# A change to a kernel

A Trainium2 kernel in raw Bass. Each change is traced through the code before it is run; then its result is given, and at the end why.

## The inputs

From the reference program:

~~~python
D_MODEL = 1024
BATCH = 1
SEQ = 128
DEPTH = 1
DEC_BATCH = 1
DEC_SEQ = 2048
PAST_LEN = 256
GRID_W = 64
CONV_W = 256
CONV_K = 3
RWKV_HEADS = 8
RWKV_HEAD = 64
RWKV_W = RWKV_HEADS * RWKV_HEAD
LORA_DECAY = 64
LORA_A = 64
LORA_GATE = 128
N_DIR = 2
GN_EPS = 64e-5
SGU_GROUPS = 4
SGU_W = 256
SGU_GROUP_W = SGU_W // SGU_GROUPS
CHUNK = 128
N_BRANCH = 3
IN_SIZES = (CONV_W, CONV_W, CONV_W,
            RWKV_W, RWKV_W, RWKV_W,
            N_DIR * LORA_DECAY, N_DIR * LORA_A, LORA_GATE,
            SGU_W, SGU_W,
            N_BRANCH * D_MODEL)
IN_OFFSETS = tuple(np.cumsum(IN_SIZES)[:-1].tolist())
IN_COLS = sum(IN_SIZES)
N_EXPERTS = 16
N_GROUPS = 4
GROUP_SIZE = N_EXPERTS // N_GROUPS
TOP_K = 2
D_EXPERT = 256
MOE_BLOCK = 128
NORM_EPS = 1e-6
N_MOD = 6
kernel_name = "hybrid_flow_conv_rwkv7_sgu_moe_step"
~~~

The reference program's inputs, by name, type and shape:

~~~text
x_prompt: float32 [1, 128, 1024]
x_sample: float32 [1, 2048, 1024]
state_rwkv: float32 [1, 1, 2, 8, 64, 64]
c: float32 [1, 1024]
c_ctx: float32 [1024]
norm1_g: float32 [1, 1024]
norm2_g: float32 [1, 1024]
final_g: float32 [1024]
ada_w: float32 [1, 1024, 6144]
ada_b: float32 [1, 6144]
w_in: float32 [1, 1024, 6272]
conv_w: float32 [1, 3, 256]
rwkv_w0: float32 [1, 2, 512]
rwkv_w2: float32 [1, 2, 64, 512]
rwkv_a0: float32 [1, 2, 512]
rwkv_a2: float32 [1, 2, 64, 512]
rwkv_g2: float32 [1, 128, 512]
rwkv_k_k: float32 [1, 512]
rwkv_k_a: float32 [1, 512]
rwkv_r_k: float32 [1, 8, 64]
rwkv_lnx_w: float32 [1, 512]
rwkv_lnx_b: float32 [1, 512]
sgu_ln_g: float32 [1, 256]
sgu_ln_b: float32 [1, 256]
sgu_ws: float32 [1, 4, 128, 128]
sgu_bs: float32 [1, 4, 128]
proj_conv: float32 [1, 256, 1024]
proj_rwkv: float32 [1, 512, 1024]
proj_sgu: float32 [1, 256, 1024]
w_out: float32 [1, 1024, 1024]
router_w: float32 [1024, 16]
router_b: float32 [16]
exp_w1: float32 [1, 16, 1024, 256]
exp_w3: float32 [1, 16, 1024, 256]
exp_w2: float32 [1, 16, 256, 1024]
~~~

## The kernel

This version passes the check below. Parts that the changes do not touch are left out, as marked.

~~~python
from contextlib import ExitStack
import numpy as np
import concourse.bass as bass
from concourse import mybir
F32 = mybir.dt.float32
U32, I32 = mybir.dt.uint32, mybir.dt.int32
ALU = mybir.AluOpType
ACT = mybir.ActivationFunctionType
X_AXIS = mybir.AxisListType.X
P = 128
D = 1024
KD = D // P
NT = 17
LAT = 16
H, N = 8, 64
W = H * N
# ... lines 17 to 23 left out
CWLO, CALO, CGLO, CSU, CSV, CGATE = 2304, 2432, 2560, 2688, 2944, 3200
# ... lines 25 to 29 left out
NCONST = 12
# ... lines 31 to 36 left out
WSLOTS = 4
EARLY = 3
def shape_constants():
    i = np.arange(P)
    r, c = i[:, None], i[None, :]
    m = np.zeros((NCONST, P, P), np.float32)
# ... lines 43 to 63 left out
def after(e, sem, t, per=1):
    e.wait_ge(sem, t * per + per)
def freed(e, sem, t, per=1):
    if not (isinstance(t, int) and t == 0):
        e.wait_ge(sem, t * per)
def over_tiles(e, step):
    for t in range(2):
        step(t, t, 0, 3)
    with e.Fori(1, LAT // 2 - 1) as j:
        step(j * 2, 0, j, 3)
        step(j * 2 + 1, 1, j, 3)
    for t in range(LAT - 2, NT):
        step(t, t % 2, t // 2, LAT - t)
class Sems:
    def __init__(self, nc, ctx):
        self.nc, self.taken = nc, []
        ctx.callback(self.clear)
# ... lines 81 to 83 left out
    def clear(self):
        self.nc.clear_and_free_semaphores(self.taken)
        self.nc.all_engine_barrier()
def load_front(e, io, scr, K, t, d):
    a, own = scr["A"][bass.ds(t, 1)], scr[f"D{d}"][bass.ds(t, 1)]
# ... lines 89 to 94 stand in the diff
            return ctx.enter_context(nc.sbuf_tensor(name, shape, F32))
        sem = Sems(nc, ctx)
        ps = ctx.enter_context(nc.psum_tensor("a_ps", [P, 8, 512], F32))
        ident = K["ident"][:, :]
        win = K["front"][:, :].rearrange("p (k n) -> p k n", k=KD)
        lw = sb("a_lora_w", [P, W])
        la = sb("a_lora_a", [P, W])
        lg = sb("a_lora_g", [P, W])
        prm = sb("a_prm", [P, 7, W])
# ... lines 104 to 108 left out
        X = [sb(f"a_x{b}", [P, D]) for b in range(2)]
        Xn = sb("a_xn", [P, D])
        hT = [sb(f"a_hT{b}", [P, KD, P]) for b in range(2)]
# ... lines 112 to 122 left out
        shared = sb("a_shared", [P, 16 * W])
        cw = [shared[:, 8 * W * i:8 * W * (i + 1)].rearrange("p (k n) -> p k n", k=KD) for i in range(2)]
        Ks, kk0, ksq, m1 = (shared[:, W * i:W * (i + 1)] for i in range(4))
# ... lines 126 to 133 left out
        ag = [sb(f"a_ag{d}", [P, W]) for d in range(2)]
        am = sb("a_am", [P, W])
        rsum = sb("a_rsum", [P, W])
        rk8 = sb("a_rk8", [P, H])
        lxb = sb("a_lxb", [P, W])
        oA = shared[:, 4 * W:7 * W].rearrange("p (k n) -> p k n", k=3)
        oD = [shared[:, (7 + 3 * d) * W:(10 + 3 * d) * W].rearrange("p (k n) -> p k n", k=3) for d in range(2)]
        oO = shared[:, 13 * W:15 * W].rearrange("p (k n) -> p k n", k=2)
        tw = [oD[d][:, 2, :] for d in range(2)]
        ta = ag
        oC = shared[:, 15 * W:16 * W].rearrange("p (k n) -> p k n", k=4)
# ... lines 145 to 150 left out
        spare = [hT[1][0:2, 0:4, :], hT[1][0:2, 4:8, :]]
# ... lines 152 to 155 left out
        s = {n: sem("a_" + n) for n in (
# ... lines 157 to 159 left out
            "k_ok", "r_ok", "v_ok", "sv_ok", "kk0_ok", "ksq_ok", "n2_ok", "st_ok", "mv_ok", "var_ok", "sq_ok",
# ... lines 161 to 166 left out
        ada_in = [sem(f"a_ada_in{i}") for i in range(2)]
        GROUPS = {"F1": ((CWLO, CSU),), "K": ((CK, CV),), "SV": ((CSV, CGATE),), "F2": ((CC, CR),),
                  "F3": ((CB, CC), (CSU, CSV)), "R": ((CR, CK),), "V": ((CV, CWLO),)}
        win_in = {name: sem("a_win_in_" + name) for name in GROUPS}
        x_in = [sem(f"a_x_in{b}") for b in range(2)]
        st_h = [sem(f"a_st_h{b}") for b in range(2)]
        def tile_of(ap, t):
            return ap[bass.ds(t, 1)].rearrange("a p n -> (a p) n")
        with nc.Block() as block:
            @block.sync
            def _(sp):
# ... lines 178 to 180 left out
                w_v = io["w_in"].rearrange("(k p) n -> p k n", p=P)
                def load_ada(n):
                    sp.dma_start(cw[n % 2], ada[:, :, n * 512:(n + 1) * 512]).then_inc(ada_in[n % 2], 16)
                def load_group(name):
                    for lo, hi in GROUPS[name]:
                        sp.dma_start(win[:, :, lo:hi], w_v[:, :, lo:hi]).then_inc(win_in[name], 16)
                def load_late(c):
                    at = 2 * D + c * P
                    sp.dma_start(aw[:, :, :], ada[:, :, bass.ds(at, P)]).then_inc(s["aw_in"], 16)
                sp.dma_start(K["ident"][:, :], io["consts"][:, IDENT, :]).then_inc(s["ident_in"], 16)
                sp.dma_start(crow, io["c_all"].rearrange("v (k p) -> (v k) p", p=P)).then_inc(s["c_in"], 16)
                sp.dma_start(prow[0:16, :], io["ada_b"][0:2 * D].rearrange("(k p) -> k p", p=P)).then_inc(s["rows_in"], 16)
# ... lines 193 to 225 left out
                def step(t, b, n, left):
                    last = left == 0
# ... lines 228 to 250 left out
                    if last:
# ... lines 252 to 254 left out
                        for name in ("stA", "stD0", "stD1"):
                            sp.wait_ge(s[name], 16 * LAT)
                        for d in range(2):
                            load_front(sp, io, scr, K, (0, LAT - 1)[d], d)
                        sp.dma_start(K["const"][:, :, :], io["consts"]).then_inc(K["const_in"], 16)
# ... lines 260 to 285 left out
            def _(act):
# ... lines 287 to 305 left out
                def step(t, b, n, left):
                    last = left == 0
# ... lines 308 to 324 left out
                    nc.scalar.activation(Ks[:, :], ps[:, B5, :], ACT.Copy).then_inc(s["k_ok"], 1)
# ... lines 326 to 328 left out
                    nc.scalar.activation(oA[:, 0, :], ps[:, B7, :], ACT.Copy).then_inc(s["r_ok"], 1)
# ... lines 330 to 353 left out
            def _(dve):
# ... lines 355 to 365 left out
                def late_part(c, i, at):
                    dve.wait_ge(s["aw_in"], at * 16 + 16)
                    if i == 0:
                        freed(dve, s["late_ps"], c)
                    for k in range(KD):
                        for v in range(2):
# ... lines 372 to 374 left out
                            else:
                                dve.wait_ge(s["acc_ok"], at * 14 + 2 * (k - 1) + v + 1)
# ... lines 377 to 408 left out
                def step(t, b, n, left):
                    last = left == 0
# ... lines 411 to 413 left out
                    else:
                        dve.wait_ge(s["part_ok"], 4 * LAT)
# ... lines 416 to 535 left out
            def _(pool):
                pool.wait_ge(s["prm_in"], 16 * 18)
                def step(t, b, n, left):
                    last = left == 0
# ... lines 540 to 582 left out
            def _(pe):
# ... lines 584 to 590 left out
                def by_feature(bank, cols, b):
                    for j, c in enumerate(cols):
                        for k in range(KD):
                            ins = nc.tensor.matmul(ps[:, bank, j * P:(j + 1) * P], win[:, k, c:c + P], hT[b][:, k, :],
                                                   start=k == 0, stop=k == KD - 1)
                    return ins
                def by_token(bank, c, width, b):
                    for k in range(KD):
                        ins = nc.tensor.matmul(ps[:, bank, 0:width], hT[b][:, k, :], win[:, k, c:c + width],
# ... lines 600 to 608 left out
                both = sil[:, :].rearrange("p (v k) -> p k v", v=2)
# ... lines 610 to 615 left out
                for n in range(4):
                    pe.wait_ge(ada_in[n % 2], 16 * (n // 2 + 1))
                    for k in range(KD):
                        ins = nc.tensor.matmul(ps[0:2, EB[n], :], both[:, k, :], cw[n % 2][:, k, :],
# ... lines 620 to 630 left out
                def step(t, b, n, left):
                    last = left == 0
# ... lines 633 to 642 left out
                    by_token(B5, CK, W, b).then_inc(s["K"], 1)
# ... lines 644 to 654 left out
                    by_token(B7, CR, W, b).then_inc(s["R"], 1)
                    after(pe, s["k_ok"], t)
                    weights("V")
                    by_token(B5, CV, W, b).then_inc(s["V"], 1)
                    if not last:
# ... lines 660 to 669 left out
                    after(pe, s["r_ok"], t)
                    nc.tensor.matmul(ps[:, B7, :], ALO[0:64, :], la[0:64, :], start=True, stop=True).then_inc(s["AL0"], 1)
                    if not last:
# ... lines 673 to 689 left out
def stage_scan(nc, io, scr, K):
    with ExitStack() as ctx:
        def sb(name, shape):
            return ctx.enter_context(nc.sbuf_tensor(name, shape, F32))
# ... lines 694 to 697 left out
        sem = Sems(nc, ctx)
        ps = ctx.enter_context(nc.psum_tensor("b_ps", [P, 8, 512], F32))
        const = K["const"]
        ident = K["ident"][:, :]
        F = K["F"]
        FR, FKK, FKD, FKA, FSG = range(5)
        home = iter(K["rest"])
        def from_front(n):
            return [next(home) for i in range(n)]
        def by_four(ap):
# ... lines 708 to 715 stand in the diff
        QT, RT, KT = ([by_four(ap) for ap in from_front(n)] for n in (4, 2, 2))
        QT = [QT[0:2], QT[2:4]]
        BT = each2("bT", [P, 4, P])
        Ar, AT = each2("ar", [P, H, P]), sb("b_at", [P, H, P])
        AL5 = each("al5", [P, H, P])
        ArbT, AqkT, ArkT = (each(n, [P, H, P]) for n in ("arbT", "aqkT", "arkT"))
        TZ, TI, TIT, U = (each(n, [P, H, P]) for n in ("tz", "ti", "tiT", "u"))
        Xs, Us, Yo = from_front(2), from_front(2), from_front(2)
        Shd, SN = each("shd", [P, 4, P]), each("sn", [P, 4, N])
        TA, TT, tmp = sb("b_ta", [P, SB, SB]), sb("b_tt", [P, HR, SB]), sb("b_tmp", [P, HR * HR])
        def per_dir(name, n=2):
            return [sem(f"b_{name}{d}") for d in range(n)]
        def per_group(name):
            return [[sem(f"b_{name}{d}{g}") for g in range(2)] for d in range(2)]
        const_in, s0_in, s_out, clear_ok = K["const_in"], sem("b_s0_in"), sem("b_s_out"), sem("b_clear_ok")
# ... lines 731 to 733 left out
        pm_ps, pm_ok, fac_ok = per_dir("pm_ps"), per_dir("pm_ok"), per_dir("fac_ok")
        q_ok, r_ok, b_ok, k_ok = per_dir("q_ok"), per_dir("r_ok"), per_dir("b_ok"), per_dir("k_ok")
# ... lines 736 to 740 left out
        at_ok = sem("b_at_ok")
        a_st, ta_in, tt0_ok, tm_ok, ts_ok, tt_st = (sem("b_" + n) for n in (
# ... lines 743 to 758 left out
        def tile_at(d, q):
            if isinstance(q, int) and q == LAT:
                return LAT
# ... lines 762 to 764 left out
        def over_group(c):
            return const[:, c, :].unsqueeze(1).broadcast_to([P, 4, P])
# ... lines 767 to 785 left out
        with nc.Block() as block:
            @block.sync
            def _(sp):
                def load_v(t, d, b):
                    sp.dma_start(V[d][b][:, :], tile_of(scr["A"], t)[:, 2 * W:3 * W]).then_inc(v_in[d][b], 16)
                def diagonal_out(t, b):
# ... lines 792 to 795 left out
                    for d, tile in ((0, Ar[0][b]), (1, AT)):
                        for i in range(4):
                            own = slice(SB * i, SB * i + SB)
                            at = 32 * d + 8 * i
                            sp.dma_start(scr["a32"][at:at + 8].rearrange("s (r c) -> r s c", r=SB), tile[own, :, own])\
# ... lines 801 to 805 left out
                def inverse_in(t):
# ... lines 807 to 813 left out
                    for d in range(2):
                        for g in range(2):
                            freed(sp, tr5_ok[d][g], t)
                        for i in range(4):
                            own = slice(SB * i, SB * i + SB)
                            at = 32 * d + 8 * i
                            sp.dma_start(TZ[d][own, :, own], scr["t32"][at:at + 8].rearrange("s (r c) -> r s c", r=SB))\
# ... lines 821 to 825 left out
                def step(q, b, n, left):
                    first = isinstance(q, int) and q == 0
                    one = [tile_at(d, q + 1 if left > 1 else LAT) for d in range(2)]
# ... lines 829 to 834 left out
                    for d in range(2):
                        if not first:
                            sp.wait_ge(const_in, 16)
                            after(sp, y_ok[d], q - 1)
                            sp.dma_start(tile_of(scr[f"Y{d}"], past[d]), Yo[d][:, :]).then_inc(y_st[d], 16)
                        if left > 0:
                            sp.wait_ge(const_in, 16)
                            freed(sp, y_ps[d], q)
# ... lines 843 to 848 stand in the diff
                    sp.dma_start(io["state_new"][d], SN[d][:, :, :]).then_inc(s_out, 16)
                for d in range(2):
                    sp.wait_ge(y_st[d], 16 * NT)
                sp.wait_ge(s_out, 32)
            @block.scalar
            def _(act):
                a = nc.scalar.activation
                def own_decay(t, d):
                    after(act, f_in[d], t, 32)
                    freed(act, q_ok[d], t)
                    a(EX[d][:, :], F[d][:, FSG, :], ACT.Exp, scale=DECAY).then_inc(x_ok[d], 1)
                def decays(t, d):
                    after(act, cum_ps[d], t)
                    freed(act, k_ok[d], t)
                    freed(act, b_ok[d], t)
                    a(EI[d][:, :], bank(d, 3), ACT.Exp)
                    a(EN[d][:, :], bank(d, 3), ACT.Exp, scale=-1.0).then_inc(e_ok[d], 1)
                def sums(t, b, d):
                    after(act, pm_ps[d], t)
                    if not (isinstance(t, int) and t < 2):
                        after(act, fac_ok[d], t - 2)
                    both = bank(d, 3)[:, 0:4 * N].rearrange("p (j n) -> p j n", j=4)
                    a(PM[d][b][:, :, :], both[:, :, 0:2], ACT.Exp).then_inc(pm_ok[d], 1)
                def front(t, tiles):
                    for d in range(2):
                        after(act, k_ok[d], t - 1)
                        after(act, b_ok[d], t - 1)
                        after(act, pm_ps[d], t - 1)
# ... lines 877 to 902 left out
                def identity(t):
                    freed(act, tt_st, t, 32)
                    a(flat(TT[:, :, :]), flat(const[:, START:START + 4, :]), ACT.Copy).then_inc(tt0_ok, 1)
# ... lines 906 to 917 left out
                front(1, [tile_at(d, 1) for d in range(2)])
# ... lines 919 to 924 left out
                def step(q, b, n, left):
                    two = [tile_at(d, q + 2 if left > 2 else LAT) for d in range(2)]
# ... lines 927 to 936 left out
                    if left > 1:
                        front(q + 2, two)
# ... lines 939 to 969 left out
            def _(pool):
# ... lines 971 to 974 left out
                def scaled(t, b, d):
# ... lines 976 to 978 left out
                    g_.tensor_tensor(Rt[d][:, :], F[d][:, FR, :], EI[d][:, :], ALU.mult).then_inc(r_ok[d], 1)
                    if not (isinstance(t, int) and t < 2):
                        after(pool, n_ps[d], t - 2)
                    g_.tensor_tensor(Kt[d][b][:, :], F[d][:, FKD, :], EN[d][:, :], ALU.mult).then_inc(k_ok[d], 1)
# ... lines 983 to 992 left out
            def _(dve):
# ... lines 994 to 997 left out
                def before_token(t, d):
                    after(dve, f_in[d], t, 32)
                    after(dve, x_ok[d], t)
                    v_.tensor_tensor(EX[d][:, :], F[d][:, FKK, :], EX[d][:, :], ALU.mult).then_inc(kx_ok[d], 1)
                def scaled_q(t, d):
# ... lines 1003 to 1005 left out
                    v_.tensor_tensor(Qt[d][:, :], EX[d][:, :], EI[d][:, :], ALU.mult).then_inc(q_ok[d], 1)
                def scaled_b(t, b, d):
# ... lines 1008 to 1010 left out
                    v_.scalar_tensor_tensor(Bt[d][b][:, :], F[d][:, FKA, :], -1.0, EN[d][:, :], ALU.mult, ALU.mult)\
                        .then_inc(b_ok[d], 1)
# ... lines 1013 to 1105 left out
            def _(pe):
                def mm(out, lhsT, rhs, start=True, stop=True):
                    return nc.tensor.matmul(out, lhsT, rhs, start=start, stop=stop)
                def slot(h):
                    return 4 * (h % 2) + h // 2
                def cumulate(t, d):
                    after(pe, f_in[d], t, 32)
                    mm(bank(d, 3), const[:, CUMI[d], :], F[d][:, FSG, :]).then_inc(cum_ps[d], 1)
                def sums(t, d):
# ... lines 1115 to 1118 left out
                    ins.then_inc(pm_ps[d], 1)
                def by_feature(at, src, done):
                    for j in range(4):
                        ins = nc.tensor.transpose(at[:, j * P:(j + 1) * P], src[:, j * P:(j + 1) * P], ident)
                    ins.then_inc(done, 1)
                def product(left_, right, i, r, done):
                    for j in range(4):
                        for d, g in PAIRS[r]:
                            u = 64 * g
                            ins = mm(bank(d, i)[:, j * P:(j + 1) * P], left_[d][u:u + 64, j, :], right[d][u:u + 64, j, :])
                            if j == 3:
                                ins.then_inc(done[d][g], 1)
# ... lines 1131 to 1160 left out
                def step(q, b, n, left):
                    qT, bT = [QT[0][b], QT[1][b]], [BT[0][b], BT[1][b]]
                    def turn_r(d):
                        after(pe, r_ok[d], q)
                        freed(pe, us_ok[d], q)
                        by_feature(bank(d, 0), Rt[d], rT_ps[d])
                    def turn_k(d):
                        after(pe, k_ok[d], q)
# ... lines 1169 to 1200 left out
                    for d in range(2):
# ... lines 1202 to 1205 left out
                        for j in range(4):
                            mm(bank(d, 1)[:, j * P:(j + 1) * P], qT[d][:, j, :], Shd[d][:, j, :], stop=False)
                            for h in (2 * j, 2 * j + 1):
                                ins = mm(bank(d, 1)[:, h * N:(h + 1) * N], AqkT[d][:, slot(h), :], V[d][b][:, h * N:(h + 1) * N],
                                         start=False, stop=h % 2 == 1)
                        ins.then_inc(xx_ps[d], 1)
                    for d, g in GROUPS:
# ... lines 1213 to 1215 left out
                        for i in range(4):
                            k = 4 * g + i
                            ins = mm(bank(d, 2 * g)[:, i * P:(i + 1) * P], AL5[d][:, k, :], (TIT[0], TZ[1])[d][:, k, :])
                        ins.then_inc(u5_ps[d][g], 1)
                    for d, g in GROUPS:
# ... lines 1221 to 1223 left out
                        for i in range(4):
                            k = 4 * g + i
                            ins = mm(bank(d, 2 * g + 1)[:, i * P:(i + 1) * P], (TZ[0], TI[1])[d][:, k, :], U[d][:, k, :])
                        ins.then_inc(w5_ps[d][g], 1)
                    for d in range(2):
# ... lines 1229 to 1232 left out
                        for k in range(H):
                            ins = mm(bank(d, 2)[lo, k * N:(k + 1) * N], Ar[d][b][hi, k, lo], TIT[d][hi, k, hi])
# ... lines 1235 to 1243 left out
                    for d in range(2):
# ... lines 1245 to 1248 left out
                        for k in range(H):
                            ins = mm(bank(d, 1)[lo, k * N:(k + 1) * N], TI[d][lo, k, lo], U[d][lo, k, 0:64])
                        ins.then_inc(w6_ps[d], 1)
                    for d in range(2):
                        after(pe, t6_ok[d], q)
                        for h in range(H):
                            ins = mm(bank(d, 0)[:, h * N:(h + 1) * N], TIT[d][:, slot(h), :], Xs[d][:, h * N:(h + 1) * N])
                        ins.then_inc(u_ps[d], 1)
                    for d in range(2):
                        after(pe, us_ok[d], q)
                        for j in range(4):
                            two = slice(j * P, (j + 1) * P)
                            mm(bank(d, 2)[:, two], Kt[d][b][:, two], V[d][b][:, two], stop=False)
                            ins = mm(bank(d, 2)[:, two], Bt[d][b][:, two], Us[d][:, two], start=False)
# ... lines 1263 to 1266 left out
                    for d in range(2):
                        for j in range(4):
                            mm(bank(d, 1)[:, j * P:(j + 1) * P], RT[d][:, j, :], Shd[d][:, j, :], stop=False)
                            for h in (2 * j, 2 * j + 1):
                                own = slice(h * N, (h + 1) * N)
                                mm(bank(d, 1)[:, own], ArkT[d][:, slot(h), :], V[d][b][:, own], start=False, stop=False)
                                ins = mm(bank(d, 1)[:, own], ArbT[d][:, slot(h), :], Us[d][:, own], start=False, stop=h % 2 == 1)
                        ins.then_inc(y_ps[d], 1)
                over_tiles(pe, step)
def stage_merge(nc, io, scr, K):
    with ExitStack() as ctx:
        def sb(name, shape):
            return ctx.enter_context(nc.sbuf_tensor(name, shape, F32))
# ... lines 1280 to 1286 stand in the diff
        rw = sb("c_rw", [P, KD * NEXP + RCOLS - NEXP])
        rowp = sb("c_rowp", [P, 3, D])
        ga1, g2, sh2 = (rowp[:, i, :] for i in range(3))
        lnx = sb("c_lnx", [P, W])
        hT = sb("c_hT", [P, KD, P])
        cs = sb("c_cs", [P, 4, P])
        ya, yb = sb("c_ya", [P, W]), sb("c_yb", [P, W])
        ob = sb("c_ob", [P, 2, W])
        s8 = [K["pt"][:, 4 + H * i:4 + H * (i + 1)] for i in range(6)]
        yT = sb("c_yT", [P, 4, P])
        Gs = [sb(f"c_gs{b}", [P, 3 * P]) for b in range(2)]
        Ms = Gs
# ... lines 1299 to 1305 stand in the diff
        s = {n: sem("c_" + n) for n in (
            "w_in", "wp_in", "wo_in", "pad_ok", "rp_in", "h_in", "cs_in", "y_in", "x_in", "ysum", "m_ok", "mean_ok", "yc_ok", "sq_ok",
# ... lines 1308 to 1314 stand in the diff
            step(0, 0, 0, 3)
            with e.Fori(0, LAT // 2 - 1) as j:
                step(j * 2 + 1, 1, j, 3)
                step(j * 2 + 2, 0, j + 1, 3)
            step(LAT - 1, 1, LAT // 2 - 1, 1)
            step(LAT, 0, LAT // 2, 0)
        def first(t):
            return isinstance(t, int) and t == 0
        with nc.Block() as block:
            @block.sync
            def _(sp):
                def load_h(t):
                    sp.dma_start(hT[:, :, :].rearrange("p k n -> p (k n)"), tile_of(scr["h"], t)).then_inc(s["h_in"], 16)
# ... lines 1328 to 1331 left out
                late = scr["late"].rearrange("(v i k) p -> v i (k p)", v=2, i=4)
                def load_rows(v):
                    sp.dma_start(ga1, late[v, 0].partition_broadcast(P)).then_inc(s["rp_in"], 16)
                    sp.dma_start(g2, late[v, 2].partition_broadcast(P)).then_inc(s["rp_in"], 16)
                    sp.dma_start(sh2, late[v, 1].partition_broadcast(P)).then_inc(s["rp_in"], 16)
                def load_cs(t):
# ... lines 1338 to 1359 stand in the diff
                sp.dma_start(rw[:, 0:KD * NEXP].rearrange("p (k n) -> p k n", k=KD), io["router_w"].rearrange("(k p) n -> p k n", p=P)).then_inc(s["wo_in"], 16)
                def step(t, b, n, left):
                    freed(sp, s["P_ps"], t, KD)
                    if not first(t):
                        load_cs(t)
                    sp.wait_ge(s["w_in"], 16)
                    freed(sp, s["st_x"], t, 16)
                    sp.wait_ge(s["w_in"], 16)
# ... lines 1368 to 1372 left out
                    if left > 0:
                        sp.wait_ge(s["w_in"], 16)
                        after(sp, s["yT_ps"], t)
                        load_y(t + 1)
                        sp.wait_ge(s["w_in"], 16)
# ... lines 1378 to 1388 left out
                    sp.wait_ge(s["w_in"], 16)
                    after(sp, s["h2_ok"], t)
                    sp.dma_start(tile_of(scr["h2"], t), h2[:, :]).then_inc(s["st_h"], 16)
# ... lines 1392 to 1395 left out
            def _(act):
# ... lines 1397 to 1406 left out
                def step(t, b, n, left):
                    for j in range(KD):
# ... lines 1409 to 1417 left out
                        a(Gs[j % 2][:, :], ps[:, GB[j % 3], 0:3 * P], ACT.Sigmoid).then_inc(s["G_ok"], 1)
# ... lines 1419 to 1424 left out
                    a(h2[:, :], xx[:, :], ACT.Square, accum_out=s1[0]).then_inc(s["ss_ok"], 1)
# ... lines 1426 to 1429 left out
            def _(pool):
                g = nc.gpsimd
                pool.wait_ge(s["w_in"], 16)
# ... lines 1433 to 1444 left out
                def step(t, b, n, left):
# ... lines 1446 to 1450 left out
                    g.tensor_tensor(xx[:, :], xx[:, :], h2[:, :], ALU.add).then_inc(s["x2_ok"], 1)
                    after(pool, s["hm_ok"], t)
                    g.tensor_tensor(h2[:, :], h2[:, :], sh2, ALU.add).then_inc(s["h2_ok"], 1)
                tiles(pool, step)
            @block.vector
            def _(dve):
                v = nc.vector
                dve.wait_ge(s["w_in"], 16)
# ... lines 1459 to 1492 left out
                def step(t, b, n, left):
# ... lines 1494 to 1509 left out
                    for i in range(2):
# ... lines 1511 to 1513 left out
                        v.tensor_tensor(h2[:, i * 512:(i + 1) * 512], ga1[:, i * 512:(i + 1) * 512], ps[:, WB[i], :],
                                        ALU.mult).then_inc(s["mix_ok"], 1)
                    after(dve, s["ss_ok"], t)
                    v.tensor_scalar(s1[1], s1[0], 1.0 / D, EPS, ALU.mult, ALU.add).then_inc(s["ms_ok"], 1)
# ... lines 1518 to 1521 left out
                    v.scalar_tensor_tensor(h2[:, :], xx[:, :], s1[3], g2, ALU.mult, ALU.mult)\
# ... lines 1523 to 1528 left out
            def _(pe):
                def mm(out, lhsT, rhs, start, stop):
                    return nc.tensor.matmul(out, lhsT, rhs, start=start, stop=stop)
                def turn_h2(t):
                    after(pe, s["h2_ok"], t)
                    freed(pe, s["lg_ok"], t)
                    for half in range(2):
                        for k in range(4):
                            c = (4 * half + k) * P
                            ins = nc.tensor.transpose(ps[:, HB[half], k * P:(k + 1) * P], h2[:, c:c + P], ident)
                        ins.then_inc(s["hT_ps"], 1)
                def logits(t):
                    after(pe, s["hT_ok"], t, 2)
                    for k in range(KD):
                        ins = mm(ps[:, TB, 0:RCOLS], h2T[:, k, :], rw[:, k * NEXP:k * NEXP + RCOLS], k == 0, k == KD - 1)
                    ins.then_inc(s["lg_ps"], 1)
                def step(t, b, n, left):
                    def gates(j):
                        if first(t) and j % 2 == 0:
                            pe.wait_ge(wg_in[j // 2], 48)
                        if j >= 3:
                            pe.wait_ge(s["G_ok"], t * KD + j - 2)
# ... lines 1551 to 1559 stand in the diff
                        if j >= 2:
                            pe.wait_ge(s["M_ok"], t * KD + j - 1)
                        else:
                            freed(pe, s["M_ok"], t, KD)
                        parts = [(0, [(0, cs[:, 0, :]), (1, cs[:, 1, :])]),
                                 (1, [(2 + i, yT[:, i, :]) for i in range(4)]),
                                 (2, [(6, cs[:, 2, :]), (7, cs[:, 3, :])])]
                        for br, terms in parts:
                            for i, (k, rhs) in enumerate(terms):
                                ins = mm(ps[:, PB[j % 2], br * P:(br + 1) * P], wp[:, k, j * P:(j + 1) * P], rhs,
# ... lines 1570 to 1596 left out
                    for i in range(2):
                        freed(pe, s["mix_ok"], t, 2)
                        for k in range(KD):
# ... lines 1600 to 1603 left out
                            ins = mm(ps[:, WB[i], :], mT[:, k, :], wo[:, k, i * 512:(i + 1) * 512], k == 0, k == KD - 1)
# ... lines 1605 to 1609 left out
def load_expert(e, io, K, x, done):
    i = x % WSLOTS
    e.dma_start(K["wu"][:, i, :, 0:FE], io["exp_w1"][x].rearrange("(k p) n -> p k n", p=P)).then_inc(done, 16)
    e.dma_start(K["wu"][:, i, :, FE:2 * FE], io["exp_w3"][x].rearrange("(k p) n -> p k n", p=P)).then_inc(done, 16)
    e.dma_start(K["wd"][:, i, :, :], io["exp_w2"][x].rearrange("(k p) n -> p k n", p=P)).then_inc(done, 16)
def stage_route(nc, io, scr, K):
    with ExitStack() as ctx:
        def sb(name, shape, dt=F32):
            return ctx.enter_context(nc.sbuf_tensor(name, shape, dt))
        sem = Sems(nc, ctx)
        ps = ctx.enter_context(nc.psum_tensor("r_ps", [P, 3, 512], F32))
# ... lines 1621 to 1624 left out
        sc, bi, mb, mb2, key, eq, oh, tmp, base = (sb("r_" + n, [P, NT, E]) for n in (
            "sc", "bi", "mb", "mb2", "key", "eq", "oh", "tmp", "base"))
# ... lines 1627 to 1647 left out
        sig_ok, step_ok, cnt_ps, ones_ok = (sem("r_" + n) for n in ("sig_ok", "step_ok", "cnt_ps", "ones_ok"))
        blk_ok, pos_ok, src_ps, plan_ok = (sem("r_" + n) for n in ("blk_ok", "pos_ok", "src_ps", "plan_ok"))
# ... lines 1650 to 1653 left out
        with nc.Block() as block:
# ... lines 1655 to 1678 left out
            def _(dve):
# ... lines 1680 to 1725 left out
                at = dst[:, :, :].rearrange("p k t -> p (k t)")
# ... lines 1727 to 1757 left out
def stage_experts(nc, io, scr, K):
    with ExitStack() as ctx:
        def sb(name, shape):
            return ctx.enter_context(nc.sbuf_tensor(name, shape, F32))
        sem = Sems(nc, ctx)
        ps = ctx.enter_context(nc.psum_tensor("e_ps", [P, 8, 512], F32))
        ident = K["ident"][:, :]
        S = 4
# ... lines 1766 to 1773 left out
        w_in, x_in = [sem(f"e_w_in{i}") for i in range(WSLOTS)], [sem(f"e_x_in{i}") for i in range(S)]
        w_ok = sem("e_w_ok")
        y_st = [sem(f"e_y_st{i}") for i in range(2)]
        x2_in = sem("e_x2_in")
        xT_ps, xT_ok, up_ps, sg_ok, sl_ok, a_ok, aT_ps, aT_ok, y_ps, y_ok = (sem("e_" + n) for n in (
# ... lines 1779 to 1787 left out
        with nc.Block() as block:
            @block.sync
            def _(sp):
                for e in range(NEXP + 1):
# ... lines 1792 to 1798 left out
                    if e >= 1:
                        if e - 1 < EARLY:
                            sp.wait_ge(K["early_in"], 48 * e)
                        else:
                            uses = (e - 1) // WSLOTS + int((e - 1) % WSLOTS >= EARLY)
                            sp.wait_ge(w_in[(e - 1) % WSLOTS], 48 * uses)
                        sp.nop().then_inc(w_ok, 1)
                    if e == WSLOTS:
                        sp.dma_start(K["fg"][:, :], io["final_g"].partition_broadcast(P)).then_inc(x2_in, 16)
# ... lines 1808 to 1876 left out
            def _(pe):
                def mm(out, lhsT, rhs, start, stop):
                    return nc.tensor.matmul(out, lhsT, rhs, start=start, stop=stop)
# ... lines 1880 to 1904 left out
                def step(b, i, n, last):
# ... lines 1906 to 1912 left out
                    for k in range(KD):
                        ins = mm(ps[:, UB[i % 2], :], xT[i % 2][:, k, :], wu[:, bass.ds(slot, 1), k, :], k == 0, k == KD - 1)
# ... lines 1915 to 1917 left out
                    if not last:
# ... lines 1919 to 1924 left out
def stage_combine(nc, io, scr, K):
    with ExitStack() as ctx:
        def sb(name, shape):
            return ctx.enter_context(nc.sbuf_tensor(name, shape, F32))
        sem = Sems(nc, ctx)
        home = iter(K["big"][:, i * D:(i + 1) * D] for i in range(24))
        r = [[next(home) for i in range(2)] for k in range(2)]
        x, fg = K["x2"], K["fg"]
        ga2 = K["big"][:, 22 * D:24 * D].rearrange("p (v n) -> p v n", v=2)
        p_in = sem("f_p_in")
# ... lines 1935 to 1939 left out
        r_in, y_st = ([sem(f"f_{n}{i}") for i in range(2)] for n in ("r_in", "y_st"))
        g_ok, a_ok, b_ok, c_ok, x3_ok, ss_ok, ms_ok, sd_ok, rs_ok, y_ok = (sem("f_" + n) for n in (
            "g_ok", "a_ok", "b_ok", "c_ok", "x3_ok", "ss_ok", "ms_ok", "sd_ok", "rs_ok", "y_ok"))
# ... lines 1943 to 1946 left out
        with nc.Block() as block:
# ... lines 1948 to 1961 left out
            def _(pool):
                rows = scr["yr"].rearrange("b p n -> (b p) n")
                for t in range(NT):
                    if t >= 2:
                        pool.wait_ge(b_ok, t - 1)
# ... lines 1967 to 1971 left out
            def _(act):
                def first_row(t, b, n):
                    after(act, r_in[b], n, 32)
                    after(act, g_ok, t)
                    if not (isinstance(t, int) and t < 2):
                        act.wait_ge(b_ok, t - 1)
# ... lines 1978 to 1992 left out
            def _(dve):
                v = nc.vector
                dve.wait_ge(p_in, 32)
                def gates(t, b):
                    if not (isinstance(t, int) and t < 2):
                        dve.wait_ge(a_ok, t - 1)
                        dve.wait_ge(b_ok, t - 1)
                    v.tensor_copy(g1[b][:, :], K["gate"][:, :, bass.ds(t, 1)].rearrange("p k a -> p (k a)"))\
                        .then_inc(g_ok, 1)
                def mean_square(t):
                    after(dve, ss_ok, t)
                    v.tensor_scalar(ms[:, :], ss[:, :], 1.0 / D, EPS, ALU.mult, ALU.add).then_inc(ms_ok, 1)
                def normalise(t, b, n):
# ... lines 2006 to 2009 left out
                    v.scalar_tensor_tensor(yo[b][:, :], x3[b][:, :], rs[:, :], fg[:, :], ALU.mult, ALU.mult)\
                        .then_inc(y_ok, 1)
                gates(0, 0)
                def step(t, b, n, left):
# ... lines 2014 to 2020 left out
                    v.scalar_tensor_tensor(acc2[:, :], r[1][b][:, :], g1[b][:, 1:2], acc[b][:, :], ALU.mult, ALU.add)\
                        .then_inc(b_ok, 1)
                    after(dve, b_ok, t)
# ... lines 2024 to 2031 left out
def program(nc, io, scr):
    with ExitStack() as ctx:
        K = {"logits": ctx.enter_context(nc.sbuf_tensor("logits", [P, NT * NEXP], F32)),
             "ident": ctx.enter_context(nc.sbuf_tensor("ident", [P, P], F32)),
             "pt": ctx.enter_context(nc.sbuf_tensor("pt", [P, 118], F32)),
# ... lines 2037 to 2054 stand in the diff
        spare = K["wu"][:, EARLY, :, :].rearrange("p k n -> p (k n)")
        K["rc"], K["up"] = spare[:, 0:ROUTE_COLS], spare[:, ROUTE_COLS:ROUTE_COLS + P]
        K["rb"] = spare[:, ROUTE_COLS + P:ROUTE_COLS + P + NEXP]
        stage_merge(nc, io, scr, K)
        K["dest"] = ctx.enter_context(nc.sbuf_tensor("dest", [P, 2, NT], U32))
        K["src"] = ctx.enter_context(nc.sbuf_tensor("src", [P, NB], U32))
# ... lines 2061 to 2067 stand in the diff
SCRATCH = {"late": (2 * 4 * KD, P), "h": (NT, P, D), "cs": (NT, P, 4 * P), "A": (NT, P, 3 * W), "D0": (NT, P, 3 * W),
           "D1": (NT, P, 3 * W), "O": (NT, P, 2 * W), "Y0": (NT, P, W),
           "Y1": (NT, P, W), "x2": (NT, P, D), "h2": (NT, P, D),
           "yr": (NB, P, D), "a32": (2 * H * 4, SB * SB), "t32": (2 * H * 4, SB * SB)}
NAMES = ["s_" + n for n in SCRATCH] + ["state_new", "y_all"]
def kernel(**inputs):
# ... lines 2074 to 2078 left out
    a = {
        "x_all": _np.concatenate([f["x_sample"][0], f["x_prompt"][0]]).reshape(NT, P, D),
# ... lines 2081 to 2084 left out
        "rwkv_w2": f["rwkv_w2"][0].reshape(P, W),
        "rwkv_a2": f["rwkv_a2"][0].reshape(P, W),
        "rwkv_r_k": f["rwkv_r_k"][0].reshape(W),
# ... lines 2088 to 2090 left out
    for n in ("norm1_g", "norm2_g", "ada_w", "ada_b", "w_in", "conv_w", "rwkv_w0", "rwkv_a0", "rwkv_g2", "rwkv_k_k",
# ... lines 2092 to 2095 left out
    io, arrays = {}, {}
    for n, v in a.items():
        arrays["in_" + n] = _np.ascontiguousarray(v)
        io[n] = nc.dram_tensor("in_" + n, v.shape, _mybir.dt.float32, kind="ExternalInput").ap()
    scr = {n: nc.dram_tensor("s_" + n, shape, _mybir.dt.float32, kind="Internal").ap() for n, shape in SCRATCH.items()}
    for n, shape in (("y_all", (NT, P, D)), ("state_new", (2, P, 4, N))):
        io[n] = nc.dram_tensor(n, shape, _mybir.dt.float32, kind="ExternalOutput").ap()
    program(nc, io, scr)
    r = _run(nc, [arrays], core_ids=[0]).results[0]
    y = r["y_all"].reshape(NT * P, D)
    state = r["state_new"].reshape(2, 2, N, 4, N).transpose(0, 3, 1, 4, 2).reshape(1, 1, 2, H, N, N)
    return y[None, LAT * P:].copy(), y[None, :LAT * P].copy(), _np.ascontiguousarray(state)
~~~

## The check

Each version is built for the chip and then run in the instruction-level simulator with its race detector on. The run must end, and the outputs must be finite and agree with the reference within bounds. A version can fail by a data race, a semaphore race, a deadlock, NaN or inf, wrong values, a read of memory that it has not written, or a refusal by the build. The simulator fills memory that was never written with NaN and refuses most reads of bytes that still belong to an earlier tile. The race detector takes semaphore waits and drains, with what follows from them, as order. Queue order serves between TensorE's matmuls and transposes, except in the row-tile case below; on another engine it does not order a compute instruction's write after an earlier compute instruction's read, whatever the distance. It also counts as data races, when nothing orders them, two engines on one PSUM bank and 32-partition quadrant, reads included; two matmuls from different row tiles of one tiling mode into one bank and quadrant; and two Pool instructions in which different Q7 cores both read or both write the same 16 partitions, the cores being counted from each operand's start partition. A wait on an engine's compute instruction covers its earlier compute instructions. Most reads of SBUF or PSUM bytes last written under another tensor's name are refused, padding included.

## Change 1, to the kernel above

~~~diff
--- before.py
+++ after.py
@@ -89,6 +89,11 @@
     for part, src in ((K["F"][d][:, 0:2, :], a.rearrange("a p n -> (a p) n")[:, 0:2 * W]),
                       (K["F"][d][:, 2:5, :], own.rearrange("a p n -> (a p) n"))):
         e.dma_start(part.rearrange("p a n -> p (a n)"), src).then_inc(K["f_in"][d], 16)
+def load_gate_weights(e, io, K, i):
+    w_v = io["w_in"].rearrange("(k p) n -> p k n", p=P)
+    for br in range(3):
+        c = CGATE + br * D + i * 2 * P
+        e.dma_start(K["wg"][:, i, br, :, :], w_v[:, :, c:c + 2 * P]).then_inc(K["wg_in"][i], 16)
 def stage_tokens(nc, io, scr, K):
     with ExitStack() as ctx:
         def sb(name, shape):
@@ -708,8 +713,9 @@
             return ap.rearrange("p (j n) -> p j n", j=4)
         def from_front2():
             return [from_front(2) for d in range(2)]
+        EX = from_front(2)
         V = from_front2()
-        EI, EN, EX = from_front(2), from_front(2), from_front(2)
+        EI, EN = from_front(2), from_front(2)
         PM, fac = each2("pm", [P, 4, 2]), each("fac", [P, 4])
         Qt, Rt = from_front(2), from_front(2)
         Bt, Kt = from_front2(), from_front2()
@@ -843,6 +849,10 @@
                             load_v(one[d], d, 1 - b)
                 over_tiles(sp, step)
                 for d in range(2):
+                    for done in (q_ok, r_ok, k_ok, b_ok, pm_ps):
+                        after(sp, done[d], LAT)
+                load_gate_weights(sp, io, K, 0)
+                for d in range(2):
                     after(sp, y_ok[d], LAT)
                     sp.dma_start(tile_of(scr[f"Y{d}"], LAT), Yo[d][:, :]).then_inc(y_st[d], 16)
                     sp.wait_ge(s_ok[d], 1)
@@ -1280,7 +1290,7 @@
         sem = Sems(nc, ctx)
         ps = ctx.enter_context(nc.psum_tensor("c_ps", [P, 8, 512], F32))
         ident = K["ident"][:, :]
-        wg = K["big"][:, :].rearrange("p (k n) -> p k n", k=KD)
+        wg = K["wg"]
         wp = sb("c_wp", [P, KD, D])
         wo = sb("c_wo", [P, KD, D])
         RCOLS = 4 * NEXP
@@ -1299,7 +1309,7 @@
         mT = sb("c_mT", [P, KD, P])
         h2T = mT
         xx = sb("c_xx", [P, D])
-        h2 = sb("c_h2", [P, D])
+        h2 = K["h2"]
         s1 = [K["pt"][:, i:i + 1] for i in range(4)]
         GB, PB, WB, TB = (0, 1, 2), (3, 4), (5, 6), 7
         HB = (TB, WB[0])
@@ -1308,7 +1318,7 @@
             "v_ok", "ve_ok", "sd_ok", "rs_ok", "yn_ok", "yw_ok", "yo_ok", "yf_ok", "yT_ps", "yT_ok",
             "G_ps", "G_ok", "P_ps", "M_ok", "mg_ok", "W_ps", "mix_ok", "x2_ok", "ss_ok", "ms_ok", "sx_ok", "rx_ok",
             "hm_ok", "h2_ok", "hT_ps", "hT_ok", "lg_ps", "lg_ok", "st_x", "st_h")}
-        wg_in = [sem(f"c_wg_in{i}") for i in range(4)]
+        wg_in = K["wg_in"]
         def tile_of(ap, t):
             return ap[bass.ds(t, 1)].rearrange("a p n -> (a p) n")
         def tiles(e, step):
@@ -1338,22 +1348,16 @@
                     sp.dma_start(cs[:, :, :].rearrange("p k n -> p (k n)"), tile_of(scr["cs"], t)).then_inc(s["cs_in"], 16)
                 def load_x(t):
                     sp.dma_start(xx[:, :], tile_of(io["x_all"], t)).then_inc(s["x_in"], 16)
-                def load_gate_weights(i):
-                    for br in range(3):
-                        c = br * D + i * 2 * P
-                        sp.dma_start(wg[:, :, c:c + 2 * P], w_v[:, :, CGATE + c:CGATE + c + 2 * P]).then_inc(wg_in[i], 16)
                 load_y(0)
                 load_h(0)
-                w_v = io["w_in"].rearrange("(k p) n -> p k n", p=P)
-                load_gate_weights(0)
                 sp.dma_start(lnx[:, :], io["rwkv_lnx_w"].partition_broadcast(P)).then_inc(s["w_in"], 16)
                 load_cs(0)
-                load_gate_weights(1)
+                load_gate_weights(sp, io, K, 1)
                 sp.dma_start(wp[:, 0:2, :], io["proj_conv"].rearrange("(k p) n -> p k n", p=P)).then_inc(s["wp_in"], 16)
                 sp.dma_start(wp[:, 2:6, :], io["proj_rwkv"].rearrange("(k p) n -> p k n", p=P)).then_inc(s["wp_in"], 16)
                 sp.dma_start(wp[:, 6:8, :], io["proj_sgu"].rearrange("(k p) n -> p k n", p=P)).then_inc(s["wp_in"], 16)
-                load_gate_weights(2)
-                load_gate_weights(3)
+                load_gate_weights(sp, io, K, 2)
+                load_gate_weights(sp, io, K, 3)
                 load_x(0)
                 load_rows(0)
                 sp.dma_start(wo[:, :, :], io["w_out"].rearrange("(k p) n -> p k n", p=P)).then_inc(s["wo_in"], 16)
@@ -1551,9 +1555,8 @@
                         else:
                             freed(pe, s["G_ok"], t, KD)
                         for br in range(3):
-                            c = br * D + j * P
                             for k in range(KD):
-                                ins = mm(ps[:, GB[j % 3], br * P:(br + 1) * P], wg[:, k, c:c + P], hT[:, k, :],
+                                ins = mm(ps[:, GB[j % 3], br * P:(br + 1) * P], wg[:, j // 2, br, k, (j % 2) * P:(j % 2 + 1) * P], hT[:, k, :],
                                          k == 0, k == KD - 1)
                         ins.then_inc(s["G_ps"], 1)
                     def project(j):
@@ -2037,18 +2040,18 @@
              "gs": ctx.enter_context(nc.sbuf_tensor("gs", [P, 2, 2, KD], F32))}
         across = Sems(nc, ctx)
         K["const_in"], K["f_in"] = across("const_in"), [across(f"f_in{d}") for d in range(2)]
-        with ExitStack() as both:
-            front = both.enter_context(nc.sbuf_tensor("front", [P, KD * CGATE], F32))
-            K["front"] = front
-            tile = 5 * W
-            K["F"] = [front[:, d * tile:(d + 1) * tile].rearrange("p (a n) -> p a n", a=5) for d in range(2)]
-            rest = 2 * tile + NCONST * P
-            K["const"] = front[:, 2 * tile:rest].rearrange("p (a n) -> p a n", a=NCONST)
-            K["rest"] = [front[:, at:at + W] for at in range(rest, KD * CGATE, W)]
-            stage_tokens(nc, io, scr, K)
-            stage_scan(nc, io, scr, K)
+        K["wg_in"] = [across(f"wg_in{i}") for i in range(4)]
+        front = ctx.enter_context(nc.sbuf_tensor("front", [P, KD * CGATE], F32))
+        K["front"], tile, last = front, 5 * W, KD * CGATE - NCONST * P
+        K["F"] = [front[:, d * tile:(d + 1) * tile].rearrange("p (a n) -> p a n", a=5) for d in range(2)]
+        K["const"] = front[:, last:].rearrange("p (a n) -> p a n", a=NCONST)
+        K["rest"] = [front[:, at:at + W] for at in range(2 * tile, last, W)]
+        K["big"] = front[:, 0:3 * KD * D]
+        K["h2"] = front[:, 3 * KD * D:]
+        K["wg"] = K["big"].rearrange("p (i r k n) -> p i r k n", i=4, r=3, k=KD)
+        stage_tokens(nc, io, scr, K)
+        stage_scan(nc, io, scr, K)
         K["rc_in"], K["early_in"] = across("rc_in"), across("early_in")
-        K["big"] = ctx.enter_context(nc.sbuf_tensor("big", [P, 3 * KD * D], F32))
         up = WSLOTS * KD * 2 * FE
         K["wu"] = K["big"][:, 0:up].rearrange("p (s k n) -> p s k n", s=WSLOTS, k=KD)
         K["wd"] = K["big"][:, up:].rearrange("p (s k n) -> p s k n", s=WSLOTS, k=2)
@@ -2061,7 +2064,7 @@
         K["gate"] = ctx.enter_context(nc.sbuf_tensor("gate", [P, 2, NT], F32))
         K["plan"] = ctx.enter_context(nc.sbuf_tensor("plan", [1, 3, NB], I32))
         K["x2"] = ctx.enter_context(nc.sbuf_tensor("x2_all", [P, NT, D], F32))
-        K["fg"] = ctx.enter_context(nc.sbuf_tensor("final_rows", [P, D], F32))
+        K["fg"] = K["h2"]
         stage_route(nc, io, scr, K)
         stage_experts(nc, io, scr, K)
         stage_combine(nc, io, scr, K)
~~~

### Trace

**Step 1, hunks in order.**
- A new `load_gate_weights(e, io, K, i)` makes three DMAs into `K["wg"][:, i, br, :, :]`, each adding 16 to `K["wg_in"][i]`.
- In scan, `EX` takes the first two `home` pieces, ahead of `V`.
- At the end of scan's SP stream there are ten new waits (`q_ok, r_ok, k_ok, b_ok, pm_ps` for each d), then the group 0 load.
- In merge, `wg`, `h2` and `wg_in` come from K. The local loader and its group 0 call go. Groups 1 to 3 use the new loader.
- The PE gate operand becomes `wg[:, j // 2, br, k, (j % 2) * P:(j % 2 + 1) * P]`.
- In `program`, `front` lives to the end, const moves to its tail, `big` and `h2` are views of `front`, and `wg_in` belongs to `across`.
- `K["fg"] = K["h2"]`.

**Step 2, the layout of front.** `front` has 8 * 3200 = 25600 floats. F[0] is 0..2560 and F[1] is 2560..5120. `last` = 25600 - 1536 = 24064. `rest` runs from 5120 to 24064, which is 18944 / 512 = 37 pieces. Before, it ran from 6656 to 25600, also 37 pieces, so `home` does not run short. `big` is 0..24576 and `h2` is 24576..25600, exactly D wide. Const lies on 24064..25600, over the last 512 floats of `big` and all of `h2`. The `wg` view has n = 24576 / (4*3*8) = 256, and group 0 is 0..6144.

**Step 3, what does group 0 overwrite in scan?** It covers F[0], F[1] and `rest[0]`, `rest[1]` (5120..6144). `home` is created just above, and `EX = from_front(2)` is the first printed draw from it, so those pieces are EX[0] and EX[1]. V starts at 6144, outside the load.

**Step 4, are all readers of F and EX finished?** `after(sp, done[d], LAT)` waits for 17. Each semaphore gets one increment per tile in the printed lines, and there are 17 tiles (0 to 16), so 17 means tile 16.
- FR is read by Pool with `r_ok`, and FKD by Pool with `k_ok`.
- FKA is read by DVE with `b_ok`.
- FKK is read in `before_token`, whose product in EX feeds the DVE instruction that carries `q_ok`. The wait covers earlier DVE instructions.
- FSG is read by ACT in `own_decay` (`x_ok`, on which DVE waits before `kx_ok`), so `q_ok` implies it.
- FSG is also read by PE in `cumulate`. `decays` waits on `cum_ps` and `scaled_q` reads its EI. The `pm_ps` wait covers PE's `sums`.
- EX is last read by the `q_ok` instruction. `own_decay` itself uses `freed(act, q_ok[d], t)` before rewriting EX.

Could a later `load_front` still write F? `front(q + 2, two)` runs only for `left > 1`. At q = 14 (left 2) it loads tile 16; at q = 15 and 16 it does not run. The tile 16 load is awaited through `f_in` by `before_token`, ahead of `q_ok`. The Trainium skill's DMA page says two DMAs on one queue are not ordered and that a completion semaphore must order them; this chain supplies that. Some bodies (1003 to 1005, 1115 to 1118) are left out, but the reuse waits `k_ok`, `b_ok`, `pm_ps` printed in `front` name the same set of readers.

**Step 5, can the ten waits deadlock?** They stand after `over_tiles(sp, step)`, so SP has issued all its per-tile loads, including V for tile 16 and the Y store of tile 15. What remains on SP is the last Y store and the state stores. The awaited products of tile 16 need f_in, x_ok, e_ok and freed buffers of earlier tiles. None needs SP's last stores, so there is no cycle.

**Step 6, const moved under the win weights.** In tokens, `win` is [k][3200]. Const now falls on k = 7, columns 1664 to 3199, where it used to fall on k = 1 from column 1920 and k = 2 up to 255. Could tile 16's matmuls still be reading k = 7? Lines 252 to 254 are left out. However, the `load_front` calls just before it write 0..5120, which includes k = 0 for every column. In the passing version every group's k = 0 read had to be ordered before those writes. The printed groups increment only on their last matmul, after k = 7, so the same order covers k = 7. The const load follows in the same SP stream. Its weight DMAs also cover all k in one transfer, so their completion was already awaited.

**Step 7, the crossing into merge.** Groups 1 to 3 (6144..24576) overwrite V, the other `rest` pieces and the start of const. They are issued after stage_scan has left its Block and passed `all_engine_barrier`. The Yo stores from front are closed by `sp.wait_ge(y_st[d], 16 * NT)`. The group 0 DMA may still be in flight across the barrier. It writes only `front` 0..6144, which merge reads only behind `wg_in[0]`. `Sems.clear` of scan clears only its own `taken`, and `wg_in` belongs to `across`, so no clear meets the increment.

**Step 8, gate values.** For j = 5, br = 1: i = 2, offset 128, and the source column is CGATE + 1024 + 512 + 128 = CGATE + 1024 + 640. The old one was `br * D + j * P` = 1664, the same. For j = 7, br = 2: 2048 + 768 + 128 = 2944, again 2*1024 + 7*128. The highest column is 3200 + 3072 = 6272 = IN_COLS. Three DMAs give 48, matching `pe.wait_ge(wg_in[j // 2], 48)` at j = 0, 2, 4, 6. The operand is [128, 128] with unit step in SBUF, with dim 0 as partitions.

**Step 9, expert weights over big.** Early expert loads in merge are in left-out lines. In the old k-major layout, any expert slot of 4096 floats in `wu` spanned columns of every gate group, so their wait had to cover all gates of the last tile. It covers the new layout too. `wu` and `wd` still fill 16384 + 8192 = 24576, leaving `h2` alone.

**Step 10, h2 and fg.** The first printed h2 write in merge is DVE's `mix_ok` product, both halves, before Pool reads it; the old const readers lie behind the barrier. `fg` is loaded at `e == WSLOTS` in experts, after merge has ended. Whether the final `st_h` is awaited is in lines left out. scr["h2"] has to be complete for the experts anyway, and the old `c_h2` was released at the same point. All these bytes now carry the name `front`, for writers and readers alike, so the name rule raises nothing.

**Step 11, space.** Tokens and scan hold 100 KiB in front as before. Merge held 96 + 4 KiB (`big`, `c_h2`) and now holds 100. Later stages held 96 + 4 (`big`, `final_rows`) and now hold 100. Four semaphores are added during tokens and scan; that total cannot be formed from the printed lines.

**Step 12, weighing.** No fault was found. The riskiest new access is the group 0 DMA over F and EX while scan is still running, closed by `after(sp, done[d], LAT)` over the five semaphores. The residual risk lies in an unseen reader of EX or F, or in a semaphore limit. The forecast is that the version should pass.

Verdict before the run: it passes the check (chance of passing: 90 in 100).

### Result

The version passed the check. It also gave the right result on a Trainium2 chip.

## Why change 1 passed

A near version was refused by the build:

~~~text
AssertionError: ran out of SBUF while allocating tensor c_h2 (dt.float32[128, 1024]); need 4096B, have 0B (base=229344, top=229344)
  line 2105, in kernel: program(nc, io, scr)
  line 2060, in program: stage_merge(nc, io, scr, K)
  line 1312, in stage_merge: h2 = sb("c_h2", [P, D])
  line 1289, in sb: return ctx.enter_context(nc.sbuf_tensor(name, shape, F32))
~~~

From that version to this one:

~~~diff
--- before.py
+++ after.py
@@ -1310,5 +1310,5 @@
         h2T = mT
         xx = sb("c_xx", [P, D])
-        h2 = sb("c_h2", [P, D])
+        h2 = K["h2"]
         s1 = [K["pt"][:, i:i + 1] for i in range(4)]
         GB, PB, WB, TB = (0, 1, 2), (3, 4), (5, 6), 7
@@ -2048,4 +2048,5 @@
         K["rest"] = [front[:, at:at + W] for at in range(2 * tile, last, W)]
         K["big"] = front[:, 0:3 * KD * D]
+        K["h2"] = front[:, 3 * KD * D:]
         K["wg"] = K["big"].rearrange("p (i r k n) -> p i r k n", i=4, r=3, k=KD)
         stage_tokens(nc, io, scr, K)
@@ -2064,5 +2065,5 @@
         K["plan"] = ctx.enter_context(nc.sbuf_tensor("plan", [1, 3, NB], I32))
         K["x2"] = ctx.enter_context(nc.sbuf_tensor("x2_all", [P, NT, D], F32))
-        K["fg"] = ctx.enter_context(nc.sbuf_tensor("final_rows", [P, D], F32))
+        K["fg"] = K["h2"]
         stage_route(nc, io, scr, K)
         stage_experts(nc, io, scr, K)
~~~

The place that broke in the near version is SBUF space in `stage_merge`. `front` is now entered on `ctx` and lives to the end. It holds 25600 floats, 102400 bytes per partition. The old `big` held 24576 floats, 98304 bytes, and `c_h2` added 4096, so merge paid 102400 in all.

The near version kept `front` whole and still called `sb("c_h2", [P, D])`. That made 106496, and the build answered "need 4096B, have 0B (base=229344, top=229344)". `K["h2"] = front[:, 3 * KD * D:]` takes the 1024 floats that `big` leaves in `front`, so `h2` needs no new bytes. No printed merge allocation follows `c_h2`, so by the message merge now ends exactly at the top. `K["fg"] = K["h2"]` saves the same 4096 bytes later; whether `final_rows` would have fitted is not run.

The deciding rule, live allocations within the top, comes from the message. The Trainium skill's SBUF page gives about 208 KiB usable; the message's top is 229344, 32 bytes under 224 KiB.

The early group 0 load overwrites only `F` and `EX`. `after(sp, done[d], LAT)` over `q_ok, r_ok, k_ok, b_ok, pm_ps` holds it behind their printed readers.

The trace in hindsight. The forecast was right. Step 11 decided the space question: 96 + 4 KiB before against 100 after, in merge and in the later stages. Steps 3 and 4 closed the early load. 

Recounted: 18944 / 512 = 37 pieces, group 0 at 0..6144, const from column 1664 of k = 7, source column CGATE + 1664 for j = 5 and br = 1, end column 6272.

Steps 4, 6, 9 and 10 rested partly on left-out lines: `scaled_q`'s waits, the wait before `load_front`, the early expert waits and the final `st_h`. The pass settles these for the check, along with the semaphore count; the chip gave the right result in its own run.

To carry over. When a buffer's lifetime is stretched across stages so that a later one can be a view of it, compare bytes live in each later stage before and after. Where a later stage has no room for the difference, the larger buffer's surplus has to be reused or other bytes freed (here 4096 bytes were reused for `h2` and `fg`), and the last readers of any part loaded early must be awaited.
